# A change to a kernel

A Trainium2 kernel in raw Bass. Each change is traced through the code before it is run; then its result is given, and at the end why.

## The inputs

From the reference program:

~~~python
D_MODEL = 1024
BATCH = 1
SEQ = 256
DEPTH = 1
GRID_W = 64
CTX_LEN = 256
NORM_EPS = 1e-6
N_MOD = 6
NA_HEADS = 16
NA_HEAD_DIM = 64
NA_WIDTH = NA_HEADS * NA_HEAD_DIM
NA_KH = 8
NA_KW = 16
ROPE_BASE = 10000.0
SSD_WIDTH = 2 * D_MODEL
SSD_HEAD_DIM = 64
SSD_HEADS = SSD_WIDTH // SSD_HEAD_DIM
SSD_GROUPS = 4
SSD_STATE = 128
SSD_CONV = 5
SSD_CHUNK = 128
SSD_XBC = SSD_WIDTH + 2 * SSD_GROUPS * SSD_STATE
N_EXPERTS = 16
EXPERT_FF = 2048
EC_CAPACITY_FACTOR = 2
IN_COLS = 3 * NA_WIDTH + SSD_WIDTH + SSD_XBC + 2 * SSD_HEADS + 2 * D_MODEL
DEPTH_2 = 2
HEAD_DIM = 64
A_HEADS = 4
A_VDIM = 2 * HEAD_DIM
B_HEADS = 8
B_BRANCHES = ((128, 1), (512, 4), (2048, 16))
B_BLOCK = 128
C_HEADS = 16
C_Q_RANK = 384
C_KV_RANK = 256
C_NOPE = 64
C_ROPE = 32
C_VDIM = 64
C_SCALE = (C_NOPE + C_ROPE) ** -0.5
IDX_HEADS = 8
IDX_DIM = 64
IDX_ROPE = 32
TOPK_MAX = 256
Q_BLOCK = 128
D_FF = 4 * D_MODEL
PLE_DIM = 256
ROPE_THETA = 10000.0
EPS = 1e-6
N_EVEN = (DEPTH_2 + 1) // 2
F32 = jnp.float32
def setup_inputs(seed=0):
    out = dict(first_inputs(seed))
    for name, value in second_inputs(seed + 1).items():
        if name != "x":
            out[name + "_2"] = value
    return out
def setup_inputs(seed=0):
    import zlib
    import numpy as np
    out = dict(_drawn_inputs(seed))
    spreads = {}
    factors = {'norm_post_ffn': 3.268,
     'na_rpb': 7.136,
     'ssd_d_skip': 4.442,
     'g_cq_2': 2.743,
     'g_ckv_2': 5.435}
    for name, (base, spread) in spreads.items():
        noise = np.random.default_rng([zlib.crc32(name.encode()), seed]).standard_normal(out[name].shape)
        drawn = base * np.exp(spread * noise) if base else spread * noise
        out[name] = jnp.asarray(drawn.astype(out[name].dtype))
    for name, factor in factors.items():
        out[name] = (out[name] * factor).astype(out[name].dtype)
    return out
~~~

## The kernel

This version passes the check below. Parts that the changes do not touch are left out, as marked.

~~~python
from contextlib import ExitStack
import numpy as np
import concourse.bass as bass
from concourse import mybir
F32 = mybir.dt.float32
F32R = mybir.dt.float32r
ALU = mybir.AluOpType
ACT = mybir.ActivationFunctionType
AX = mybir.AxisListType
P = 128
L = 256
TT = L // P
D = 1024
KT = D // P
# ... lines 15 to 21 left out
SSD_W, SSD_HEADS, SSD_G, SSD_N, CONV = 2048, 32, 4, 128, 5
# ... lines 23 to 26 left out
C_HEADS, CQ, CKV, CROPE, CNOPE = 16, 384, 256, 32, 64
# ... lines 28 to 34 left out
LAM_INIT = 0.2
# ... lines 36 to 47 left out
def constants():
# ... lines 49 to 80 left out
    tab = np.stack([na[0] * s, na[1] * s, na[0], na[1], ab[0] * s, ab[1] * s, ab[0], ab[1],
# ... lines 82 to 97 left out
def layouts(v):
# ... lines 99 to 110 left out
    pc = [col(a["b_ada"][0])] + [col(a["norm_" + n][0]) for n in ("pre_mix", "post_mix", "pre_ffn", "post_ffn")]
# ... lines 112 to 163 left out
def build(nc, d, out):
    es = ExitStack()
    with es:
# ... lines 167 to 183 left out
        tab = late[:, 3 * D:4 * D].rearrange("p (i l) -> p i l", l=L)
# ... lines 185 to 195 left out
        lam = sb("lam", [P, 8])
        sT = sb("sT", [P, KT, 32 + 2 * (ADA_SET - 1)])
        small = sb("small", [P, 64])
        epsc = sb("epsc", [P, 1])
        bank = [es.enter_context(nc.psum_tensor(f"bank{i}", [P, 512], F32)) for i in range(8)]
# ... lines 201 to 204 left out
        def tb(name):
            return (tab_na if name.startswith("na") else tab)[:, TAB.index(name) % 4, :]
        def pc(name, i, n=1):
            return pcol[:, PCOL[name] + i:PCOL[name] + i + n]
        ident, ones = cm("ident"), cm("ones")
# ... lines 210 to 229 left out
        gemm_ready, gemm_freed = sem("gemm_ready"), sem("gemm_freed")
        rows_ready = sem("rows_ready")
        dve_step, act_step, pool_step = sem("dve_step"), sem("act_step"), sem("pool_step")
# ... lines 233 to 237 left out
        sq_done, std_done, xn_done, tr_ready = (sem(n) for n in ("sq_done", "std_done", "xn_done", "tr_ready"))
        post_squared, post_gained, post_std, x_done, norm_std, norm_done, turn_ready, hn_made = (sem(n) for n in (
# ... lines 240 to 246 left out
        def stepper(eng, s):
            def link(ins):
                counts[id(s)] = counts.get(id(s), 0) + 1
                ins.then_inc(s, 1)
                eng.wait_ge(s, counts[id(s)])
            return link
# ... lines 253 to 262 left out
        GROUP, groups = {}, 0
        for name, n in ([(f"{t}{h}", 4) for h in (0, 1) for t in "qkv"] + [("dt", 1)]
                        + [(f"{t}{g}", n) for g in range(SSD_G) for t, n in (("xs", 4), ("bc", 2), ("z", 4))]
                        + [("gates", 16), ("na", 8), ("ssd", 8)]
                        + [("aq", 4), ("ak", 4), ("av", 2), ("bq", 4), ("bk", 4), ("bv", 2), ("up0", 32), ("ple0", 4)]
# ... lines 268 to 272 left out
        SPLIT = []
        def chunk(name, src, kt, n, released=None, split=False):
            if released is None:
                used[0] += 1
                released = (chunk_used, used[0])
            CHUNK[name] = len(chunks)
            NAME_OF[len(chunks)] = name
            chunks.append((src, kt, n, released))
            if split:
                assert kt * n <= SLOT // 2
                SPLIT.append(name)
        def ada_chunk(i):
            chunk(f"ada{i}", d["w_ada"][0, i], KT, 512, (ada_ready, i + 1))
        for i in range(ADA_FIRST):
# ... lines 287 to 293 stand in the diff
        def narrow_chunk(name, src, n, group_end):
            chunk(name, src, KT, n, (gemm_ready, group_end), True)
        for h in (0, 1):
            for i, t in enumerate("qkv"):
                if t == "v":
                    token_chunks(f"v{h}", d["w_in_v"], h, GROUP[f"v{h}"] + 4)
                else:
# ... lines 301 to 311 left out
        for u in range(4):
            for k in range(2):
                chunk(f"ssd_{u}{k}", d["w_ssd"][k, u], KT, 256, (gemm_ready, GROUP["ssd"] + 2 * u + 2) if k else None, True)
        ROWS = {}
        nrows = [0]
        def rows_chunks(name, w, split=False):
            ROWS[name] = nrows[0]
            nrows[0] += 4
            for h in range(2):
                for u in range(1 + split):
                    n = D // (1 + split)
                    chunk(f"{name}{h}{u}", w[u, h], n // P, 512,
# ... lines 324 to 369 left out
        def slot(name):
            c = CHUNK[name]
            _, kt, n, _ = chunks[c]
            return ring[:, c % SLOTS, 0:kt * n].rearrange("p (t n) -> p t n", t=kt)
        hi_made, lo_made = sem("hi_made"), sem("lo_made")
        def halves_of(name, memory):
            c = CHUNK[name]
            _, kt, n, _ = chunks[c]
            return [memory[:, c % SLOTS, i * SLOT // 2:i * SLOT // 2 + kt * n] for i in range(2)]
        def split_upper(act, name):
            c = CHUNK[name]
            act.wait_ge(slot_full[c % SLOTS], slot_count(c))
            act.copy(halves_of(name, ring_parts)[1], halves_of(name, ring)[0]).then_inc(hi_made, 1)
        def split_lower(dve, name):
            lo, hi = halves_of(name, ring_parts)
            dve.wait_ge(hi_made, SPLIT.index(name) + 1)
            dve.tensor_tensor(lo, halves_of(name, ring)[0], hi, ALU.subtract).then_inc(lo_made, 1)
        PIECE = 512
        def split_lower_pool(pool, name):
            lo, hi = halves_of(name, ring_parts)
            whole = halves_of(name, ring)[0]
            _, kt, n, _ = chunks[CHUNK[name]]
            pool.wait_ge(hi_made, SPLIT.index(name) + 1)
            for c in range(0, kt * n, PIECE):
                ins = pool.tensor_tensor(lo[:, c:c + PIECE], whole[:, c:c + PIECE], hi[:, c:c + PIECE], ALU.subtract)
            ins.then_inc(lo_made, 1)
# ... lines 396 to 399 left out
        def split_chunk(pe, name):
            _, kt, n, _ = chunks[CHUNK[name]]
            pe.wait_ge(lo_made, SPLIT.index(name) + 1)
            lo, hi = (x.rearrange("p (t n) -> p t n", t=kt) for x in halves_of(name, ring_parts))
# ... lines 404 to 410 left out
        def wait_chunk(pe, name):
            c = CHUNK[name]
            pe.wait_ge(slot_full[c % SLOTS], slot_count(c))
        def feat_groups(pe, name, blocks, rows, t0, t1, first, n_groups, ready=None):
            for i in range(n_groups):
                n, block = first + i, blocks + i
                w = split_chunk(pe, name if name in CHUNK else f"{name}_{block // 2}")
                c = block % 2 * P
                if n >= 4:
                    pe.wait_ge(gemm_freed, n - 3)
                for k in range(KT):
                    if ready is not None and i == 0:
                        ready(pe, k)
                    last = product3(pe, bank[n % 4][:, 0:t1 - t0], [x[:, k, c:c + P] for x in w], [x[:, k, t0:t1] for x in rows],
                                    k == 0, k == KT - 1)
                last.then_inc(gemm_ready, 1)
# ... lines 427 to 464 left out
        def rows_product(pe, name, rows, before_last):
            for t in range(TT):
                for h in range(2):
# ... lines 468 to 471 left out
                    w = slot(f"{name}{h}0")
# ... lines 473 to 488 left out
        MERGE, EXPERTS, ATTENTION, MLP, PLE, LATENT = range(6)
        POSTED, NORMED = [0, 1, 2, 3, 5, 6], [0, 1, 2, 4, 5]
        x_halves = [[xres[:, t, 512 * h:512 * h + 512] for h in range(2)] for t in range(TT)]
        hn = work[:, 0:KT * L].rearrange("p (k l) -> p k l", k=KT)
        xnm = work[:, KT * L:KT * L + TT * D].rearrange("p (t n) -> p t n", t=TT)
        AFTER_N = KT * L + TT * D
        hn_parts = parts_in_work("hn_parts", [P, 2, AFTER_N // L, L], 0)
        hn_hi, hn_lo = (hn_parts[:, i, 0:KT, :] for i in range(2))
        def root_of_rows(act, halves, junk, c, done, squared=None, first=0):
            link = stepper(act, act_step)
            for h, (ready, n, src) in enumerate(halves):
                act.wait_ge(ready, n)
                square = act.activation(junk[h], src, ACT.Square, accum_out=small[:, c + h:c + h + 1])
                if squared is None:
                    link(square)
                else:
                    square.then_inc(squared, 1)
                    act.wait_ge(squared, first + h + 1)
# ... lines 507 to 515 stand in the diff
            dve.wait_ge(x_done, 4 * end + 2 * t + 2)
            dve.wait_ge(norm_std, 2 * NORMED.index(end) + t + 1)
            link(dve.reciprocal(small[:, c:c + 1], small[:, c - 1:c]))
            for h in range(2):
                dve.tensor_scalar(xnm[:, t, 512 * h:512 * h + 512], x_halves[t][h], small[:, c:c + 1], None, ALU.mult).then_inc(norm_done, 1)
        def turn_bank(end, t, j):
            if end in (PLE, PLE + 3):
                return bank[4 + 2 * t + j]
            if end in (MLP, MLP + 3) and t == 1:
                return bank[(3, 0)[j]]
            return bank[2 * t + j]
        def halves_turned(end):
            def ready(pe, k):
                if k % 4 == 0:
                    wait_turned(pe, end, 3 + k // 4)
            return ready
        def wait_turned(pe, end, n):
# ... lines 533 to 539 stand in the diff
                    pe.wait_ge(x_done, 4 * end + 2 * t + j + 1)
                    src = xres[:, t, :]
                for k in range(4):
                    last = pe.transpose(turn_bank(end, t, j)[:, k * P:(k + 1) * P], src[:, (4 * j + k) * P:(4 * j + k + 1) * P], ident)
                last.then_inc(turn_ready, 1)
        def turned_tile(dve, end, t, mul=None, parts=False, lower=None):
            link = stepper(dve, dve_step)
            lower = hn_lo if lower is None else lower
            for j in range(2):
                dve.wait_ge(turn_ready, 4 * end + 2 * t + j + 1)
                dst = hn[:, 4 * j:4 * j + 4, t * P:(t + 1) * P]
                src = turn_bank(end, t, j)[:, :].rearrange("p (k q) -> p k q", k=4)
                if mul is None and parts:
                    hi, lo = (x[:, 4 * j:4 * j + 4, t * P:(t + 1) * P] for x in (hn_hi, gate_lo))
                    link(dve.tensor_copy(hi, src))
                    dve.tensor_tensor(lo, src, hi, ALU.subtract).then_inc(hn_made, 1)
                    continue
                if mul is None:
                    dve.tensor_copy(dst, src).then_inc(hn_made, 1)
                    continue
                m = mul[:, 4 * j:4 * j + 4].unsqueeze(2).broadcast_to([P, 4, P])
                if not parts:
                    dve.tensor_tensor(dst, src, m, ALU.mult).then_inc(hn_made, 1)
                    continue
                link(dve.tensor_tensor(hn_hi[:, 4 * j:4 * j + 4, t * P:(t + 1) * P], src, m, ALU.mult))
                for k in range(4):
                    i = 4 * j + k
                    ins = dve.scalar_tensor_tensor(lower[:, i, t * P:(t + 1) * P], src[:, k, :], mul[:, i:i + 1],
                                                   hn_hi[:, i, t * P:(t + 1) * P], ALU.mult, ALU.subtract)
                ins.then_inc(hn_made, 1)
        def post_act(act, end, ready, counts_of, junk, t):
            root_of_rows(act, [(ready, counts_of[2 * t + h], bank[4 + 2 * t + h][:, :]) for h in range(2)],
                         [junk[:, 2 * t + h, :] for h in range(2)], 32 + 8 * t, post_std, post_squared, 4 * POSTED.index(end) + 2 * t)
        def close_attention_act(act, l, end, ready, counts_of, junk):
# ... lines 574 to 587 left out
        def gained(dve, end, tmp, t, h):
            dve.wait_ge(post_squared, 4 * POSTED.index(end) + 2 * t + h + 1)
            dve.tensor_tensor(tmp[:, 2 * t + h, :], bank[4 + 2 * t + h][:, :], grow[:, 512 * h:512 * h + 512], ALU.mult).then_inc(post_gained, 1)
        def residual(dve, end, tmp, t):
            link = stepper(dve, dve_step)
            c = 36 + 8 * t
            dve.wait_ge(post_std, 2 * POSTED.index(end) + t + 1)
            link(dve.reciprocal(small[:, c:c + 1], small[:, c - 1:c]))
            dve.wait_ge(post_gained, 4 * POSTED.index(end) + 2 * t + 2)
            for h in range(2):
                x = x_halves[t][h]
                dve.scalar_tensor_tensor(x, tmp[:, 2 * t + h, :], small[:, c:c + 1], x, ALU.mult, ALU.add).then_inc(x_done, 1)
        def close_dve(dve, end, tmp, mul=None, parts=False, together=False, before_last=None):
            for h in range(2):
                gained(dve, end, tmp, 0, h)
            residual(dve, end, tmp, 0)
            if end in NORMED and not together:
                norm_dve(dve, end, 0)
            gained(dve, end, tmp, 1, 0)
            if not together:
                turned_tile(dve, end, 0, mul, parts)
            gained(dve, end, tmp, 1, 1)
            residual(dve, end, tmp, 1)
            if together:
                norm_dve(dve, end, 0)
                norm_dve(dve, end, 1)
                turned_tile(dve, end, 0, mul, parts)
            elif end in NORMED:
                norm_dve(dve, end, 1)
            if before_last is not None:
                before_last(dve)
            turned_tile(dve, end, 1, mul, parts)
# ... lines 620 to 636 left out
        x_taken, ctx_taken, x_made, ctx_made = sem("x_taken"), sem("ctx_taken"), sem("x_made"), sem("ctx_made")
        mul1_ready, first_halves = sem("mul1_ready"), sem("first_halves")
        def first_root(act, i):
            act.wait_ge(sq_done, 2 * i + 2)
            act.activation(small[:, 8 + 2 * i:10 + 2 * i], small[:, 2 * i:2 * i + 2], ACT.Sqrt, bias=epsc[:, :], scale=1.0 / D).then_inc(std_done, 1)
        def first_norm(dve, i, src, xn):
# ... lines 643 to 645 left out
            for t in range(TT):
                dve.tensor_scalar(xn[:, t, :], src[:, t, :], small[:, 16 + 2 * i + t:17 + 2 * i + t], None, ALU.mult).then_inc(xn_done, 1)
        def turn_rows(pe, xn, g, b):
# ... lines 649 to 652 left out
            last.then_inc(tr_ready, 1)
        def upper_rows(act, i, k):
            act.activation(hT_hi[:, k, i * L:(i + 1) * L], (xT, cT)[i][:, k, :], ACT.Identity,
                           bias=(mod, modc)[i][:, k:k + 1], scale=mul1[:, i, k:k + 1]).then_inc(upper_made, 1)
# ... lines 657 to 659 left out
        def lower_rows(eng, i, k, made):
            eng.wait_ge(whole_made, KT * i + k + 1)
            eng.wait_ge(upper_made, KT * i + k + 1)
            eng.tensor_tensor(hT_lo[:, k, i * L:(i + 1) * L], (x_whole, c_whole)[i][:, k, :], hT_hi[:, k, i * L:(i + 1) * L],
                              ALU.subtract).then_inc(made, 1)
        def ada_act(act):
# ... lines 666 to 670 left out
            for t in range(TT):
                act.activation(xn_x[:, t, :], x_early[:, t, :], ACT.Square, accum_out=small[:, t:t + 1]).then_inc(sq_done, 1)
            first_root(act, 0)
            act.wait_ge(slot_full[CHUNK["q0_0"] % SLOTS], slot_count(CHUNK["q0_0"]))
            hi, whole = halves_of("q0_0", ring_parts)[1], halves_of("q0_0", ring)[0]
            act.copy(hi[:, 0:1024], whole[:, 0:1024]).then_inc(first_halves, 1)
            act.copy(hi[:, 1024:2048], whole[:, 1024:2048]).then_inc(hi_made, 1)
            act.wait_ge(mul1_ready, 1)
            for k in range(KT):
                act.wait_ge(x_taken, k // 2 + 1)
# ... lines 681 to 683 left out
        def ctx_square(act, t):
            act.wait_ge(ctx_in, 16)
            act.activation(xn_c[:, t, :], ctx[:, t, :], ACT.Square, accum_out=small[:, 2 + t:3 + t]).then_inc(sq_done, 1)
        def take_ctx(act, g):
            act.wait_ge(tr_ready, 4 + g + 1)
            act.copy(cT[:, 2 * g:2 * g + 2, :], bank[6 + g % 2][:, :].rearrange("p (k l) -> p k l", k=2)).then_inc(ctx_taken, 1)
# ... lines 690 to 694 left out
        def ada_pool(pool):
            lo, hi = halves_of("q0_0", ring_parts)
            whole = halves_of("q0_0", ring)[0]
            pool.wait_ge(hi_made, 1)
            for c in range(1024, 2048, PIECE):
                ins = pool.tensor_tensor(lo[:, c:c + PIECE], whole[:, c:c + PIECE], hi[:, c:c + PIECE], ALU.subtract)
            ins.then_inc(first_halves, 1)
            for k in range(KT):
                lower_rows(pool, 1, k, ctx_made)
            pool.wait_ge(x_made, KT)
# ... lines 705 to 722 left out
        def ada_pe(pe):
# ... lines 724 to 727 left out
            for g in range(4):
                if g == 3:
                    pe.wait_ge(x_taken, 1)
# ... lines 731 to 735 left out
        def ada_dve(dve):
# ... lines 737 to 744 left out
            for g in range(4):
                dve.wait_ge(tr_ready, g + 1)
                dve.tensor_copy(xT[:, 2 * g:2 * g + 2, :], bank[5 + g % 3][:, :].rearrange("p (k l) -> p k l", k=2)).then_inc(x_taken, 1)
            dve.wait_ge(ada_ready, ADA_FIRST)
            dve.tensor_copy(ada_rows, bank[0][:, :]).then_inc(ada_copied, 1)
            lo, hi = halves_of("q0_0", ring_parts)
            dve.wait_ge(first_halves, 1)
            dve.tensor_tensor(lo[:, 0:1024], halves_of("q0_0", ring)[0][:, 0:1024], hi[:, 0:1024], ALU.subtract).then_inc(lo_made, 1)
# ... lines 753 to 756 left out
            dve.scalar_tensor_tensor(mul1[:, 0, :], mod[:, 8:16], 1.0, pc("pre_mix", 0, 8), ALU.add, ALU.mult).then_inc(mul1_ready, 1)
            dve.wait_ge(mul1_ready, 1)
            dve.wait_ge(x_taken, 4)
# ... lines 760 to 765 left out
            dve.scalar_tensor_tensor(mul1[:, 1, :], modc[:, 8:16], 1.0, pc("pre_mix", 0, 8), ALU.add, ALU.mult).then_inc(mul1_ready, 1)
# ... lines 767 to 789 left out
        def grow_pool_in(pool, i, gdiag):
            for h in range(2):
                pool.tensor_tensor(gdiag[:, 4 * h:4 * h + 4, :], ident.unsqueeze(1).broadcast_to([P, 4, P]),
                                   gain[:, i, 4 * h:4 * h + 4].unsqueeze(2).broadcast_to([P, 4, P]), ALU.mult).then_inc(gdiag_ready, 1)
        def grow_pe(pe, i, gdiag):
            pe.wait_ge(gdiag_ready, 2 * i + 2)
            for h in range(2):
                pe.matmul(bank[4 + h][:, :], ones, gdiag[:, 4 * h:4 * h + 4, :], start=True, stop=True).then_inc(grow_ready, 1)
        def grow_out(copy, eng, i):
            for h in range(2):
                eng.wait_ge(grow_ready, 2 * i + h + 1)
                copy(grow[:, 512 * h:512 * h + 512], bank[4 + h][:, :]).then_inc(grow_in, 1)
# ... lines 802 to 812 left out
        def rope_act(act, group, extra=None):
            n = rope_n["act"]
            rope_n["act"] += 1
            act.wait_ge(gemm_ready, group + 1)
# ... lines 817 to 822 left out
            act.copy(raw[:, n % 2, :], gemm_bank(group)[:, 0:L]).then_inc(gemm_freed, 1)
        def rope_pe(pe, group, swap):
            n = rope_n["pe"]
            rope_n["pe"] += 1
            pe.wait_ge(gemm_freed, group + 1)
            if n >= 2:
                pe.wait_ge(swap_freed, n if 8 <= n < 16 else n - 1)
            pe.matmul(swap_bank(n)[:, 0:L], cm(swap), raw[:, n % 2, :], start=True, stop=True).then_inc(swap_ready, 1)
        def roped_groups(pe, name, rows, t1, swap, between, ready=None, extra={}):
            n = GROUP[name]
            for b in range(4):
                feat_groups(pe, name, b, rows, 0, t1, n + b, 1, ready if b == 0 else None)
                if b:
                    rope_pe(pe, n + b - 1, swap)
                if b in extra:
                    extra[b](pe)
            between()
            rope_pe(pe, n + 3, swap)
        def rope_dve(dve, cos, sin, outs):
            link = stepper(dve, dve_step)
            n = rope_n["dve"]
            rope_n["dve"] += 1
            dve.wait_ge(swap_ready, n + 1)
            if n:
                dve.wait_ge(rope_done, n)
            link(dve.tensor_tensor(rp[:, 0, :], raw[:, n % 2, :], cos, ALU.mult))
            dve.tensor_tensor(rp[:, 1, :], swap_bank(n)[:, 0:L], sin, ALU.mult).then_inc(swap_freed, 1)
            dve.wait_ge(swap_freed, n + 1)
            for i, (dst, p0, p1) in enumerate(outs):
                ins = dve.tensor_tensor(dst, rp[p0:p1, 0, :], rp[p0:p1, 1, :], ALU.add)
                if i < len(outs) - 1:
                    link(ins)
            ins.then_inc(rope_done, 1)
# ... lines 856 to 861 left out
        class Attention:
# ... lines 863 to 874 left out
            together = 2
# ... lines 876 to 899 left out
        def att_dve(dve, A, after, lam_of=None, between={}):
            link = stepper(dve, dve_step)
            n = A.units * A.parts
            def bias(i):
# ... lines 904 to 906 left out
                if i >= SOFT:
                    dve.wait_ge(att_probs, A.first + (i - SOFT) // A.parts + 1)
# ... lines 909 to 940 left out
        def att_act(act, A, turned_free, between={}):
            n = A.units * A.parts
            for step in range(n + TURN):
# ... lines 944 to 946 left out
                if i < n:
# ... lines 948 to 951 left out
                    act.activation(s, s, ACT.Exp, bias=stat[:, LEAST, j:j + 1], scale=-1.0, accum_out=stat[:, TOTAL, j:j + 1]).then_inc(att_exp, 1)
# ... lines 953 to 964 left out
        def head_values(A, v, PT, heads, causal, first, store, banks=(4, 5)):
# ... lines 966 to 1023 left out
        def first_queries(pe):
# ... lines 1025 to 1028 left out
            def parts(name):
                lo, hi = (v.rearrange("p (t n) -> p t n", t=KT) for v in halves_of(name, ring_parts))
                return hi, lo
            hi, lo = parts("q0_0")
# ... lines 1033 to 1049 left out
            hi, lo = parts("q0_1")
# ... lines 1051 to 1711 left out
        def ssd_dve(dve):
# ... lines 1713 to 1717 left out
            def convolve(g, b):
# ... lines 1719 to 1725 left out
                for k in range(1, CONV):
                    ins = dve.scalar_tensor_tensor(c, x[:, :, k:k + L], pc("conv_w", m * CONV + k), c, ALU.mult, ALU.add)
# ... lines 1728 to 1746 left out
            def weight(g, i):
# ... lines 1748 to 1756 left out
                for dr in range(2):
                    h = slice(32 * dr + GH * g, 32 * dr + GH * g + GH)
                    if i < 2:
                        ins = dve.tensor_tensor(per_head(xdt[:, dr, i, :]), src, spread(dtv[:, i, h]), ALU.mult)
                        if dr == 0:
                            link(ins)
                    else:
                        ins = dve.tensor_tensor(per_head(xw[:, dr, i - 2, :]), src, spread(wctx[:, i - 2, h]), ALU.mult)
                        ins.then_inc(xw_done, 1)
                if i >= 2:
                    dve.wait_ge(xw_done, 4 * g + 2 * (i - 1))
                    ins = dve.drain()
# ... lines 1769 to 1781 left out
            def add_carried(g):
                for dr in range(2):
                    for t in range(TT):
# ... lines 1785 to 1787 left out
                        ins = dve.tensor_tensor(yoff[:, t, :], yoff[:, t, :], yo2, ALU.add)
# ... lines 1789 to 1950 left out
        tmp5 = work[:, r5.at:r5.at + 4 * 512].rearrange("p (j n) -> p j n", j=4)
# ... lines 1952 to 2071 left out
        def route_dve(dve):
# ... lines 2073 to 2110 left out
            def picks(half):
                experts = slice(HALF * half, HALF * half + HALF)
                for t in range(TT):
                    dve.tensor_tensor(pick5[:, t, experts], code[:, t, experts].unsqueeze(2).broadcast_to([P, HALF, CAP]),
                                      numbers.unsqueeze(1).broadcast_to([P, HALF, CAP]), ALU.is_equal).then_inc(place_pick_ready, 1)
# ... lines 2116 to 2214 left out
        def expert_act(act, e, e2):
# ... lines 2216 to 2218 left out
            act.copy(hidT[:, e2, :], bank[2][:, :]).then_inc(hid_copied, 1)
# ... lines 2220 to 2222 left out
            act.copy(yo[:, e2, :], bank[3][:, :]).then_inc(yo_done, 1)
# ... lines 2224 to 2272 left out
        tab_in, pT_in = sem("tab_in"), sem("pT_in")
# ... lines 2274 to 2306 left out
        def take_ple(act, l, i):
            t, h = i // 2, i % 2
            act.wait_ge(pp_ready, 4 * l + i + 1)
            act.copy(ppl[:, t, 512 * h:512 * h + 512], ple_bank(i)[:, :]).then_inc(pp_taken, 1)
        def mlp_pe(pe, l):
            for i in range(UPS):
                w = split_chunk(pe, f"up{l}{i}")
                for b in range(2):
# ... lines 2315 to 2318 left out
                    for k in range(KT):
                        if i == 0 and b == 0 and k % 4 == 0:
                            wait_turned(pe, (ATTENTION, LATENT)[l], 3 + k // 4)
                        hi, lo = (x[:, k, b * P:(b + 1) * P] for x in w)
# ... lines 2323 to 2351 left out
        def mlp_act(act, l):
            units = units_of(l)
            split_upper(act, units[SPLIT_EARLY])
            def round_hid(m):
                act.wait_ge(hid_squared, 2 * UPS * l + m + 1)
                act.copy(hid_hi[:, m, :], hid_s[:, m % HID_BUFS, :]).then_inc(hid_rounded, 1)
            for i in range(UPS):
                for m in (2 * i, 2 * i + 1):
# ... lines 2360 to 2363 left out
                    act.copy(hid_s[:, m % HID_BUFS, :], bank[n % 4][:, L:2 * L]).then_inc(hid_crossed, 1)
# ... lines 2365 to 2378 left out
        def mlp_dve(dve, l):
            units = units_of(l)
            dve.wait_ge(lo_made, SPLIT.index(units[SPLIT_EARLY]))
            split_lower(dve, units[SPLIT_EARLY])
            def lower_hid(m):
                dve.wait_ge(hid_rounded, 2 * UPS * l + m + 1)
                dve.tensor_tensor(hid_lo[:, m, :], hid_s[:, m % HID_BUFS, :], hid_hi[:, m, :], ALU.subtract).then_inc(hid_made, 1)
# ... lines 2386 to 2419 left out
        def load_grow(pool, i):
            pool.wait_ge(x_done, 4 * (EXPERTS, ATTENTION, MLP, LATENT)[i] + 4)
            pool.dma_start(grow[:, :], d["g_post"][i:i + 1, :].partition_broadcast(P).rearrange("q o n -> q (o n)")).then_inc(grow_loaded, 16)
# ... lines 2423 to 2463 left out
        def ple_dve(dve, l):
            link = stepper(dve, dve_step)
            for t in range(TT):
# ... lines 2467 to 2474 left out
                if l == 0:
                    if t == 1:
                        split_lower(dve, "cin0_1")
# ... lines 2478 to 2484 left out
        q_ab = {t: r6.take(4, L) for t in "ab"}
        k_ab = {t: r6.take(4, L) for t in "ab"}
        v_ab = {t: r6.take(TT, 512) for t in "ab"}
        s_ab, pr_ab = r6.take(SOFT, L), r6.take(4, L)
        PT = r6.take(2, 2, TT, P)
        first_map = r6.take(L)
        oA, squared_a = r6.take(8, P), r6.take(P)
        obT = r6.take(KT, L)
        sub = r6.take(4, 8)
        lam_sub_sum, lam_sub_root, av_ready, av_stored, sub_done, sub_ready, sub_out = (sem(n) for n in (
            "lam_sub_sum", "lam_sub_root", "av_ready", "av_stored", "sub_done", "sub_ready", "sub_out"))
# ... lines 2496 to 2499 left out
        SETS0, UNITS0, OUT0 = counted["sets"], counted["units"], counted["values"] // 2
        counted["sets"] += 2 * STEPS
        counted["units"] += STEPS_A + 2 * (STEPS - STEPS_A)
        counted["values"] += 2 * (STEPS - STEPS_A)
        def place_of_step(s):
            return ("a", s // 2, s % 2) if s < STEPS_A else ("b", (s - STEPS_A) // 2, s % 2)
        def units_to(s):
# ... lines 2507 to 2529 stand in the diff
                        rope_act(act, GROUP[t + m] + b)
                        if b % 2:
                            ab_split(split_upper, act, f"{t}{m}_{b // 2}")
                if t == "a":
                    for i in range(TT):
# ... lines 2535 to 2554 stand in the diff
                for b in range(4):
                    rope_dve(dve, tb("ab_kc"), tb("ab_ks"), [(k_ab[t][:, b, :], 0, 128)])
                    if b % 2:
                        ab_split(split_lower, dve, f"{t}k_{b // 2}")
                for u in range(2):
                    ab_split(split_lower, dve, f"{t}v_{u}")
        def ab_att_pe(pe):
            def scores(s):
# ... lines 2563 to 2571 left out
                for i in range(2):
                    half = slice(64 * i, 64 * i + 64)
                    pe.matmul(bank[i][:, 0:w], q_ab[t][half, blk, qt * P:(qt + 1) * P], k_ab[t][half, blk, 0:w],
                              start=True, stop=True).then_inc(att_scores, 1)
            def turn(s):
# ... lines 2577 to 2580 left out
                for i in range(1 if t == "a" else 2):
                    for k in range(qt + 1):
                        last = pe.transpose(bank[2][:, L * i + k * P:L * i + (k + 1) * P], pr_ab[:, soft_slot(s, i), k * P:(k + 1) * P], ident)
# ... lines 2584 to 2656 left out
        def ab_att_act(act):
# ... lines 2658 to 2664 left out
            def copy_turned(s):
# ... lines 2666 to 2673 left out
                act.copy(PT[:, s % 2, 0:sides, 0:qt + 1, :], src[:, 0:sides, 0:qt + 1, :]).then_inc(att_copied, sides)
            def store(s):
                t, blk, qt = place_of_step(s)
                if t == "a":
                    act.wait_ge(av_ready, s + 1)
                    act.copy(oA[:, s, :], bank[3][:, 0:P]).then_inc(av_stored, 1)
                    return
                act.wait_ge(att_out, OUT0 + s - STEPS_A + 1)
                act.copy(obT[:, 4 + blk, qt * P:(qt + 1) * P], bank[3][:, 0:P]).then_inc(att_stored, 1)
            for s in range(STEPS + 3):
# ... lines 2684 to 2691 left out
                if s == 10:
                    act.wait_ge(lam_sub_sum, 3)
                    act.activation(sub[:, 1, :], sub[:, 0, :], ACT.Sqrt, bias=epsc[:, :], scale=1.0 / P).then_inc(lam_sub_root, 1)
                if s == 12:
                    for r in range(2):
                        act.wait_ge(sub_ready, r + 1)
                        act.activation(obT[:, 2 * r:2 * r + 2, :], bank[6 + r][:, :].rearrange("p (i l) -> p i l", i=2), ACT.Copy,
                                       scale=pc("sub", 0)).then_inc(sub_out, 1)
            split_upper(act, units_of(0)[0])
# ... lines 2701 to 2706 stand in the diff
                if s >= 2:
                    dve.wait_ge(att_probs, units_to(s - 1))
                for i in range(2):
                    j = soft_slot(s, i)
                    dve.wait_ge(att_scores, SETS0 + 2 * s + i + 1)
                    dve.tensor_tensor_reduce(out=s_ab[:, j, 0:w], in0=bank[i][:, 0:w], in1=mask_of("ab".index(t), qt), scale=-1.0, scalar=3e38,
                                             op0=ALU.add, op1=ALU.min, accum_out=stat[:, LEAST, j:j + 1]).then_inc(att_biased, 1)
            def probs(s):
# ... lines 2715 to 2720 left out
                link(dve.reciprocal(stat[:, SHARE, j:j + 2], stat[:, TOTAL, j:j + 2]))
# ... lines 2722 to 2726 left out
                link(dve.tensor_tensor(stat[:, SHARE, j + 1:j + 2], stat[:, SHARE, j + 1:j + 2], lam[:, 5:6], ALU.mult))
                dve.scalar_tensor_tensor(pr_ab[:, j, 0:w], s_ab[:, j + 1, 0:w], stat[:, SHARE, j + 1:j + 2], first_map[:, 0:w],
                                         ALU.mult, ALU.add).then_inc(att_probs, 1)
            def square_a(s):
                dve.wait_ge(av_stored, s + 1)
                ins = dve.tensor_tensor_reduce(out=squared_a, in0=oA[:, s, :], in1=oA[:, s, :], scale=1.0, scalar=0.0,
                                               op0=ALU.mult, op1=ALU.add, accum_out=sub[:, 0, s:s + 1])
                if s == STEPS_A - 1:
                    ins.then_inc(lam_sub_sum, 1)
            def scale_a():
                dve.wait_ge(lam_sub_root, 2)
                link(dve.reciprocal(sub[:, 2, :], sub[:, 1, :]))
                link(dve.tensor_scalar(sub[:, 3, :], sub[:, 2, :], 1.0 - LAM_INIT, None, ALU.mult))
                dve.tensor_tensor(oA, oA, sub[:, 3, :].unsqueeze(2).broadcast_to([P, 8, P]), ALU.mult).then_inc(sub_done, 1)
# ... lines 2741 to 2781 left out
        AC.together = 1
# ... lines 2783 to 2791 left out
            turned_tile(dve, PLE, t, pc("mix_pre2", 8, 8), True, cin_lo)
# ... lines 2793 to 2883 left out
        def c_act(act):
            link = stepper(act, act_step)
            junk = acc.rearrange("p t l -> p (t l)")
            def latent_root(t, j):
# ... lines 2888 to 2890 left out
                act.activation(stc[:, 4 + 2 * j + t:5 + 2 * j + t], stc[:, 2 * j + t:2 * j + t + 1], ACT.Sqrt, bias=epsc[:, :],
                               scale=1.0 / n).then_inc(c_std, 1)
            def round_latent(i):
                act.wait_ge(ct_ready, i + 1)
                gain = pc("cq", i) if i < 3 else pc("ckv", i - 3)
                act.activation(latT_hi[:, i, :], latent_bank(i)[:, 0:L], ACT.Copy, scale=gain).then_inc(lat_rounded, 1)
            for i, (c, t) in enumerate(((1, 0), (0, 0), (0, 1), (1, 1))):
# ... lines 2898 to 2900 left out
                act.copy(cct[:, t, 512 * c:512 * c + w], bank[n % 4][:, 0:w]).then_inc(gemm_freed, 1)
# ... lines 2902 to 2916 left out
            for n in range(2 * IDX_HEADS):
# ... lines 2918 to 2924 left out
                if n % 2:
# ... lines 2926 to 2929 left out
                    act.copy(k_c[64:128, 2 * b + 1, :], bank[g % 4][64:128, 0:L]).then_inc(gemm_freed, 1)
            split_upper(act, "uq_1")
            for i in range(4):
# ... lines 2933 to 2935 left out
                act.copy(v_c[:, t, 512 * h:512 * h + 512], bank[n % 4][:, :]).then_inc(gemm_freed, 1)
            split_upper(act, "uq_2")
            for h in range(C_HEADS):
# ... lines 2939 to 2942 left out
                act.copy(q_c[:, h, :], bank[n % 4][:, 0:L]).then_inc(gemm_freed, 1)
# ... lines 2944 to 2946 left out
        def c_pool(pool):
            pool.wait_ge(lo_made, SPLIT.index(C_LOWERED[0]))
            for name in C_LOWERED:
                split_lower_pool(pool, name)
            pool.wait_ge(tab_in, 48)
            for h in range(C_HEADS):
                pool.wait_ge(gemm_freed, GROUP["uq"] + h + 1)
                pool.tensor_tensor(q_c[:, h, :], q_c[:, h, :], tb(("cq_even", "cq_odd")[h % 2]), ALU.mult).then_inc(q_rotated, 1)
        def c_dve(dve):
            link = stepper(dve, dve_step)
            def turned_block(i):
                b = latent_bank(i)
                dve.wait_ge(ct_ready, i + 1)
                if i < 5:
                    gain = pc("cq", i) if i < 3 else pc("ckv", i - 3)
                    dve.wait_ge(lat_rounded, ROUNDED_ROWS + i + 1)
                    ins = dve.scalar_tensor_tensor(latT_lo[:, i, :], b[:, 0:L], gain, latT_hi[:, i, :], ALU.mult, ALU.subtract)
                elif i == 6:
                    for odd in range(2):
                        p = slice(64 - 64 * odd, 128 - 64 * odd)
                        ins = dve.tensor_copy(k_c[p, odd:C_HEADS:2, :], b[p, 0:L].unsqueeze(1).broadcast_to([64, C_HEADS // 2, L]))
                        if not odd:
                            link(ins)
                else:
                    ins = dve.tensor_copy(kiT, b[:, 0:L])
                ins.then_inc(ct_out, 1)
            r0 = CQ + CKV
            def rotate_keys(t):
# ... lines 2975 to 2985 left out
                dve.tensor_copy(kr[:, 2:4, :], cct[:, t, r0 + 64:r0 + 96].unsqueeze(1).broadcast_to([P, 2, 32])).then_inc(c_rot, 1)
# ... lines 2987 to 3005 left out
            dve.wait_ge(tab_in, 48)
            for h in range(IDX_HEADS):
# ... lines 3008 to 3014 left out
                dve.tensor_tensor(qi[:, h, :], bank[g % 4][:, 0:L], tb("ci"), ALU.mult).then_inc(gemm_freed, 1)
# ... lines 3016 to 3032 left out
            dve.wait_ge(lo_made, SPLIT.index("uq_3"))
# ... lines 3034 to 3041 left out
        def _(sp):
            sp.dma_start(cc, d["cc"]).then_inc(first_in, 16)
            sp.dma_start(ident, d["cst"][:, 0:P]).then_inc(first_in, 16)
            def load(c):
                src, kt, n, _ = chunks[c]
# ... lines 3047 to 3049 left out
            for c in range(FE):
# ... lines 3051 to 3056 left out
                elif c == CHUNK["q0_1"]:
                    sp.dma_start(tab_na, d["tab"][:, 0:4, :]).then_inc(tables_in, 16)
# ... lines 3059 to 3070 left out
            def load_first_expert():
# ... lines 3072 to 3082 left out
                sp.wait_ge(x_done, 4 * MERGE + 4)
# ... lines 3084 to 3108 left out
        def _(pe):
# ... lines 3110 to 3122 left out
            for l in range(2):
                if l == 0:
                    for t in range(TT):
                        turn_tile(pe, EXPERTS, t)
# ... lines 3127 to 3133 left out
        def _(act):
# ... lines 3135 to 3138 left out
            end_stage(act, "act")
            att_act(act, NA[1], NA[1].hooks[2], each_step(ssd_ahead_act))
            end_stage(act, "act")
            ssd_act(act)
            merge_act(act)
            route_act(act)
            experts_act(act)
# ... lines 3146 to 3157 stand in the diff
                    c_act(act)
                mlp_act(act, l)
                ple_act(act, l)
        @block.vector
        def _(dve):
            ada_dve(dve)
            first_half_dve(dve)
            att_dve(dve, NA[0], NA[0].hooks[1], between=each_step(second_half_dve))
            second_rest_dve(dve)
            end_stage(dve, "dve")
            att_dve(dve, NA[1], NA[1].hooks[1], between=each_step(ssd_ahead_dve))
            end_stage(dve, "dve")
            ssd_dve(dve)
            merge_dve(dve)
            route_dve(dve)
# ... lines 3173 to 3179 stand in the diff
                    c_dve(dve)
                mlp_dve(dve, l)
                ple_dve(dve, l)
        @block.gpsimd
        def _(pool):
            ada_pool(pool)
            na_bias_pool(pool, 0, 0, 8)
            na_bias_pool(pool, 1, 0, BIASES)
            end_stage(pool, "pool")
            na_bias_pool(pool, 1, BIASES, 8)
            end_stage(pool, "pool")
            ssd_pool(pool)
# ... lines 3192 to 3203 stand in the diff
                else:
                    ple_pool(pool, 1)
                    c_pool(pool)
                split_early_pool(pool, l)
                load_grow(pool, 2 * l + 1)
def kernel(**inputs):
    import concourse.bacc as bacc
# ... lines 3211 to 3218 left out
~~~

## The check

Each version is built for the chip and then run in the instruction-level simulator with its race detector on. The run must end, and the outputs must be finite and agree with the reference within bounds. A version can fail by a data race, a semaphore race, a deadlock, NaN or inf, wrong values, a read of memory that it has not written, or a refusal by the build. The simulator fills memory that was never written with NaN and refuses most reads of bytes that still belong to an earlier tile.

## Change 1, to the kernel above

~~~diff
--- before.py
+++ after.py
@@ -287,7 +287,7 @@
             ada_chunk(i)
         def feature_chunks(name, w, first, n, group):
             for u in range(n):
-                chunk(f"{name}_{u}", w[0, first + u], KT, 256, (gemm_ready, group + 2 * u + 2), True)
+                chunk(f"{name}_{u}", w[0, first + u], KT, 256, (gemm_ready, group + 2 * u + 2), f"{name}_{u}" != "aq_0")
         def token_chunks(name, w, h, group_end):
             for u in range(2):
                 chunk(f"{name}_{u}", w[u, h], 4, 512, (gemm_ready, group_end) if u else None, True)
@@ -507,9 +507,11 @@
                 if h == 0:
                     link(act.activation(small[:, c + 2:c + 3], small[:, c:c + 1], ACT.Identity, bias=epsc[:, :], scale=1.0 / D))
             act.activation(small[:, c + 3:c + 4], small[:, c + 1:c + 2], ACT.Sqrt, bias=small[:, c + 2:c + 3], scale=1.0 / D).then_inc(done, 1)
-        def norm_act(act, end, t):
+        def norm_act(act, end, t, junk=None):
             root_of_rows(act, [(x_done, 4 * end + 2 * t + h + 1, x_halves[t][h]) for h in range(2)],
-                         [xnm[:, t, 512 * h:512 * h + 512] for h in range(2)], 48 + 8 * t, norm_std)
+                         [xnm[:, t, 512 * h:512 * h + 512] if junk is None else junk for h in range(2)], 48 + 8 * t, norm_std)
+        def root_of_tile(t):
+            return small[:, 52 + 8 * t:53 + 8 * t]
         def norm_dve(dve, end, t):
             link = stepper(dve, dve_step)
             c = 52 + 8 * t
@@ -533,7 +535,7 @@
             pe.wait_ge(hn_made, 4 * (end - 1) + n)
         def turn_tile(pe, end, t):
             for j in range(2):
-                if end in NORMED and (end, t) != (MERGE, 1):
+                if end in NORMED and end != EXPERTS and (end, t) != (MERGE, 1):
                     pe.wait_ge(norm_done, 4 * NORMED.index(end) + 2 * t + j + 1)
                     src = xnm[:, t, :]
                 else:
@@ -2507,23 +2509,83 @@
             return UNITS0 + s + max(0, s - STEPS_A)
         def soft_slot(s, i):
             return 2 * (s % 2) + i
+        whole_x = xnm.rearrange("p t (k l) -> p (t k) l", l=L)
+        X_BY_DVE, X_BY_ACT, TURNED_ROWS = 4, KT, 8
+        def first_aq_pe(pe):
+            n = GROUP["aq"]
+            wait_chunk(pe, "aq_0")
+            w = slot("aq_0")
+            for b in range(2):
+                pe.wait_ge(gemm_freed, n + b - 3)
+                for k in range(KT):
+                    if b == 0 and k % 4 == 0:
+                        pe.wait_ge(x_taken, X_BY_DVE + k // 4 + 1)
+                        pe.wait_ge(x_made, X_BY_ACT + k // 4 + 1)
+                    last = pe.matmul(bank[(n + b) % 4][:, 0:L], w[:, k, b * P:(b + 1) * P], whole_x[:, k, :], start=k == 0, stop=k == KT - 1)
+                last.then_inc(gemm_ready, 1)
+            rope_pe(pe, n, "swap32")
+            pe.wait_ge(norm_done, 4 * NORMED.index(EXPERTS) + 4)
+            for t in range(TT):
+                last = pe.matmul(bank[7][:, t * P:(t + 1) * P], ones, PT[:, 0, 0, t, :], start=True, stop=True)
+            last.then_inc(tr_ready, 1)
+            def parts_made(pe, k):
+                if k % 4 == 0:
+                    pe.wait_ge(hn_made, 4 * (EXPERTS - 1) + 2 * (k // 4) + 2)
+            for b in (2, 3):
+                feat_groups(pe, "aq", b, (hn_hi, hn_lo), 0, L, n + b, 1, parts_made if b == 2 else None)
+                rope_pe(pe, n + b - 1, "swap32")
+            rope_pe(pe, n + 3, "swap32")
         def ab_proj_pe(pe):
             for t in "ab":
                 for m in "qk":
-                    roped_groups(pe, t + m, (hn_hi, hn_lo), L, "swap32", lambda: None, halves_turned(EXPERTS) if t + m == "aq" else None)
+                    if t + m == "aq":
+                        first_aq_pe(pe)
+                    else:
+                        roped_groups(pe, t + m, (hn_hi, hn_lo), L, "swap32", lambda: None)
                 if t == "a":
                     token_groups(pe, "av", (hn_hi, hn_lo), TT, GROUP["av"])
         def take_rows(act, t, i):
             n = GROUP[t + "v"] + i
             act.wait_ge(gemm_ready, n + 1)
-            act.copy(v_ab[t][:, i, :], (bank[6 + i] if t == "b" else bank[n % 4])[:, :]).then_inc(gemm_freed, 1)
+            act.wait_ge(norm_done, 4 * NORMED.index(EXPERTS) + 4)
+            act.activation(v_ab[t][:, i, :], (bank[6 + i] if t == "b" else bank[n % 4])[:, :], ACT.Copy, scale=root_of_tile(i)).then_inc(gemm_freed, 1)
         def ab_split(split, eng, name):
             if CHUNK[name] + 3 <= CHUNK["bv_1"]:
                 split_after(split, eng, name)
+        def first_tile_act(act):
+            for j in range(2):
+                act.wait_ge(turn_ready, 4 * EXPERTS + j + 1)
+                for k in range(4):
+                    last = act.activation(whole_x[:, 4 * j + k, 0:P], turn_bank(EXPERTS, 0, j)[:, k * P:(k + 1) * P], ACT.Copy,
+                                          scale=pc("mix_pre2", 4 * j + k))
+                last.then_inc(x_made, 1)
+        def close_experts_dve(dve):
+            for t in range(TT):
+                for h in range(2):
+                    gained(dve, EXPERTS, tmp5, t, h)
+                residual(dve, EXPERTS, tmp5, t)
+            for j in range(2):
+                dve.wait_ge(turn_ready, 4 * EXPERTS + 2 + j + 1)
+                dve.tensor_tensor(whole_x[:, 4 * j:4 * j + 4, P:L], turn_bank(EXPERTS, 1, j)[:, :].rearrange("p (k q) -> p k q", k=4),
+                                  pc("mix_pre2", 4 * j, 4).unsqueeze(2).broadcast_to([P, 4, P]), ALU.mult).then_inc(x_taken, 1)
+        def part_x(dve, j):
+            link = stepper(dve, dve_step)
+            dve.wait_ge(x_made, X_BY_ACT + j + 1)
+            dve.wait_ge(x_taken, X_BY_DVE + j + 1)
+            whole, hi, lo = (x[:, 4 * j:4 * j + 4, :] for x in (whole_x, hn_hi, hn_lo))
+            link(dve.tensor_copy(hi, whole))
+            dve.tensor_tensor(lo, whole, hi, ALU.subtract).then_inc(hn_made, 2)
+        def scale_rows_dve(dve):
+            link = stepper(dve, dve_step)
+            dve.wait_ge(norm_std, 2 * NORMED.index(EXPERTS) + 2)
+            link(dve.reciprocal(small[:, 52:61:8], small[:, 51:60:8]))
+            for t in range(TT):
+                ins = dve.tensor_scalar(PT[:, 0, 0, t, :], ident, root_of_tile(t), None, ALU.mult)
+                if t == 0:
+                    link(ins)
+            ins.then_inc(norm_done, 4)
         def ab_proj_act(act):
             split_upper(act, "ak_0")
-            act.wait_ge(lam_sub_sum, 2)
-            act.activation(lam[:, 2:4], lam[:, 0:2], ACT.Exp).then_inc(lam_sub_root, 1)
             for t in "ab":
                 for m in "qk":
                     for b in range(4):
@@ -2535,20 +2597,26 @@
                         take_rows(act, "a", i)
                 for u in range(2):
                     ab_split(split_upper, act, f"{t}v_{u}")
+            act.wait_ge(lam_sub_sum, 2)
+            act.activation(lam[:, 2:4], lam[:, 0:2], ACT.Exp).then_inc(lam_sub_root, 1)
         def ab_proj_dve(dve):
             link = stepper(dve, dve_step)
+            dve.wait_ge(lo_made, SPLIT.index("aq_1"))
+            split_lower(dve, "aq_1")
+            part_x(dve, 0)
+            scale_rows_dve(dve)
+            part_x(dve, 1)
             hv = heads[:, 128:SKIP0].rearrange("p (i d) -> p i d", i=4)
             for i in range(2):
                 dve.tensor_tensor_reduce(out=oA[:, i, 0:HD], in0=hv[:, 2 * i, :], in1=hv[:, 2 * i + 1, :], scale=1.0, scalar=0.0,
                                          op0=ALU.mult, op1=ALU.add, accum_out=lam[:, i:i + 1]).then_inc(lam_sub_sum, 1)
-            dve.wait_ge(lo_made, SPLIT.index("ak_0"))
+            dve.wait_ge(tr_ready, TURNED_ROWS + 1)
+            dve.wait_ge(tab_in, 32)
+            link(dve.tensor_tensor(tab[:, :, :], tab[:, :, :], bank[7][:, 0:L].unsqueeze(1).broadcast_to([P, 4, L]), ALU.mult))
+            rope_dve(dve, tb("ab_qc"), tb("ab_qs"), [(q_ab["a"][:, 0, :], 0, 128)])
             split_lower(dve, "ak_0")
-            dve.wait_ge(tab_in, 32)
-            dve.wait_ge(lam_sub_root, 1)
-            link(dve.tensor_tensor(lam[:, 4:5], lam[:, 2:3], lam[:, 3:4], ALU.subtract))
-            link(dve.tensor_scalar(lam[:, 5:6], lam[:, 4:5], -1.0, -LAM_INIT, ALU.mult, ALU.add))
             for t in "ab":
-                for b in range(4):
+                for b in range(t == "a", 4):
                     rope_dve(dve, tb("ab_qc"), tb("ab_qs"), [(q_ab[t][:, b, :], 0, 128)])
                     if b % 2:
                         ab_split(split_lower, dve, f"{t}q_{b // 2}")
@@ -2701,6 +2769,9 @@
             close_attention_act(act, 0, ATTENTION, rows_ready, [ROWS["o0"] + j + 1 for j in range(4)], tmp_o)
         def ab_att_dve(dve):
             link = stepper(dve, dve_step)
+            dve.wait_ge(lam_sub_root, 1)
+            link(dve.tensor_tensor(lam[:, 4:5], lam[:, 2:3], lam[:, 3:4], ALU.subtract))
+            link(dve.tensor_scalar(lam[:, 5:6], lam[:, 4:5], -1.0, -LAM_INIT, ALU.mult, ALU.add))
             def bias(s):
                 t, blk, qt = place_of_step(s)
                 w = causal_w(qt)
@@ -3146,12 +3217,12 @@
             for l in range(2):
                 if l == 0:
                     act.activation(small[:, 20:21], epsc[:, :], ACT.Sqrt)
-                    split_upper(act, "aq_0")
                     for t in range(TT):
                         post_act(act, EXPERTS, scattered, [4 + 4 * NE + j + 1 for j in range(4)], tmp5, t)
+                    first_tile_act(act)
+                    split_upper(act, "aq_1")
                     for t in range(TT):
-                        norm_act(act, EXPERTS, t)
-                    split_upper(act, "aq_1")
+                        norm_act(act, EXPERTS, t, obT[:, 0:2, :])
                     ab_proj_act(act)
                     ab_att_act(act)
                 else:
@@ -3173,7 +3244,7 @@
             experts_dve(dve)
             for l in range(2):
                 if l == 0:
-                    close_dve(dve, EXPERTS, tmp5, pc("mix_pre2", 0, 8), parts=True, together=True)
+                    close_experts_dve(dve)
                     ab_proj_dve(dve)
                     ab_att_dve(dve)
                 else:
@@ -3192,12 +3263,10 @@
             route_pool(pool)
             for l in range(2):
                 if l == 0:
-                    split_lower_pool(pool, "aq_0")
-                    split_lower_pool(pool, "aq_1")
+                    load_grow(pool, 0)
                 else:
                     load_grow(pool, 2)
                 if l == 0:
-                    load_grow(pool, 0)
                     pool.wait_ge(rope_done, rope_n["dve"])
                     ple_pool(pool, 0)
                     pool.dma_start(tab[:, 0:3, :], d["tab"][:, 8:11, :]).then_inc(tab_in, 16)
~~~

### Trace

**Step 1. The diff, hunk by hunk.**
- `feature_chunks`: `aq_0` leaves `SPLIT`, so later indices for `hi_made` and `lo_made` drop by one.
- `norm_act`: takes an optional `junk`. `root_of_tile(t)` names `small` columns 52 and 60.
- `turn_tile`: for EXPERTS it waits on `x_done` and transposes `xres` into banks 0 to 3.
- New `first_aq_pe`, `first_tile_act`, `close_experts_dve`, `part_x`, `scale_rows_dve`: they touch `whole_x` (the bytes of `xnm`), `hn_hi`, `hn_lo`, `PT`, banks 0 to 3 and 7, and `x_taken`, `x_made`, `tr_ready`, `norm_done`, `hn_made`.
- `take_rows`: scales values by the row root.
- `ab_proj_act`, `ab_proj_dve`, `ab_att_dve`: the lambda work moves; `tab` is multiplied by bank 7.
- Act, vector and gpsimd blocks: new order; the Pool splits of `aq_0` and `aq_1` go; `load_grow(pool, 0)` comes earlier.

**Step 2. Split counts.** `aq_0` is no longer split by ACT or Pool. ACT runs `split_upper(act, "aq_1")`, then `ak_0`. DVE waits `lo_made >= SPLIT.index("aq_1")`, then does `aq_1` and later `ak_0` in its own order. The weights of `aq_0` are read whole through `slot("aq_0")` after `wait_chunk`. Its release `(gemm_ready, group + 2)` is met by the two increments at b = 0 and b = 1. The counts agree.

**Step 3. Semaphore bases.** `x_made` ended at KT = 8, as `pool.wait_ge(x_made, KT)` shows, so `X_BY_ACT` = 8 is right. `x_taken` took four increments (g = 0..3), so `X_BY_DVE` = 4. `tr_ready` reached 4 for x and 4 for ctx, so the ninth is `TURNED_ROWS + 1`. `norm_done` gets 4 at once, where four single increments stood. `hn_made` gets 2 twice, again 4 in all, and `parts_made` waits for +2 and +4. Later users of these counters keep their bases.

**Step 4. Does `whole_x` overlap the parts?** `ring` and `ring_parts` share element indices in `halves_of`, so parts have four-byte elements. `hn_parts` is [P, 2, 16, 256], so `hn_hi` is words 0..2047 and `hn_lo` words 4096..6143. `xnm` is words 2048..4095. There is no overlap, so `part_x` may read `whole_x` while writing both.

**Step 5. Which banks hold the turned x?** For EXPERTS, `turn_bank` returns `bank[2 * t + j]`:
- t = 0, j = 0: bank 0, read by ACT
- t = 0, j = 1: bank 1, read by ACT
- t = 1, j = 0: bank 2, read by DVE
- t = 1, j = 1: bank 3, read by DVE

The reader of bank 1 is the second trip of `first_tile_act`: four activations from `turn_bank(EXPERTS, 0, 1)`, with `x_made` reaching 10 on the last.

**Step 6. Which bank does the first query group write?** `first_aq_pe` writes `bank[(n + b) % 4]` with n = `GROUP["aq"]`. From the printed list: q, k, v twice at 4 gives 24; dt makes 25; four groups of 4 + 2 + 4 make 65; gates 81; na 89; ssd 97. So n = 97 if the left-out loop adds the counts plainly, and b = 0 writes bank 1, b = 1 bank 2.

**Step 7. Is bank 1 read before b = 0, k = 0 writes it?** At k = 0 the waits are:
- `gemm_freed >= 94`: earlier groups only.
- `x_taken >= 5`: DVE has read bank 2.
- `x_made >= 9`: ACT has read bank 0, the j = 0 trip.

Then `pe.matmul(bank[1][:, 0:L], ..., start=True)` issues. The wait for `x_made >= 10` stands at k = 4 of the same group, after four matmuls have already written bank 1. ACT may still be reading columns 0..511 of bank 1.

**Step 8. Does another path order it?** DVE reaches `x_taken` = 5 through `gained`, `residual` and `turn_ready` of tile 1. These rest on `post_squared` and `post_std`, which ACT signals in `post_act`, before `first_tile_act`. The tile 1 transposes on PE wait only for `x_done`. `wait_chunk` concerns a weight load. Nothing carries the fact that ACT's j = 1 activations have ended. In the old code the same position waited `hn_made` for 3 trips, which included t = 0, j = 1, so bank 1 was covered; the new half-by-half wait lost that cover.

The damage is concrete: the start matmul can overwrite columns 0..255, blocks k = 4 and 5 of tile 0. The Trainium skill's PSUM page says a TensorE write beside a ScalarE read of one bank and quadrant is a collision that the hardware does not arbitrate. In typical timing ACT probably finishes first, since tile 1's residual is still running on DVE, but nothing enforces it.

**Step 9. The b = 1 group.** It writes bank 2, read by DVE before `x_taken` = 5. Group b = 2 goes to bank 3, after `part_x` and hence after `x_taken` = 6. Group b = 3 goes to bank 0, read before `x_made` = 9. Only bank 1 is exposed.

**Step 10. Bank 7.** The matmul with `ones` waits `norm_done`, which follows DVE's last `gained` and, through `norm_std`, ACT's `post_act`. Both old readers of bank 7 are done. `swap_bank` is left out, so its banks cannot be compared.

**Step 11. Values.** The root is a factor per token. Queries and keys take it through the four tables in `tab`, since the rotation is linear; values take it as a per-partition scale in `take_rows`. `ones` times the diagonal of roots gives the root of each token along the free axis in every partition. `link` separates the table product from `rope_dve`. The arithmetic holds.

**Step 12. Hang check.** PE's rope of group n needs ACT's `rope_act`, which follows `norm_act` and the `ak_0` split, none waiting on PE past group n. DVE's `scale_rows_dve` needs `norm_std`, which ACT gives once `x_done` is complete. The lambda exponent waits for sums DVE makes before its first rope. No cycle appears in the printed lines. The place of `obT`, now junk for the squares, against `tmp5` depends on unseen region offsets.

**Step 13. Weighing.** Deadlock, counts and values close. What stays open is PE's write of bank 1 at b = 0, k = 0 against ACT's read of bank 1 for j = 1, ordered only by the wait at k = 4. A race detector that follows semaphores should report it even if the timing is kind. The forecast is a data race on PSUM bank 1; the remaining doubt is the left-out group loop, which fixes 97 mod 4.

Verdict before the run: it fails with a data race (chance of passing: 22 in 100).

### Result

The version failed with a data race.

~~~text
PsumBankConflict: PSUM bank conflict (core 0): PE WRITE(bank1) and the earlier Activation READ(bank1) both use PSUM bank 1, partitions 0-31, and nothing orders them: the earlier instruction is Activation instruction #600 and engine PE is only synchronized with Activation instructions through #596.
Prior Instruction I-10260 : ACT Activation out=[dt.float32@work_set+3840:[[29120, 128], [1, 128]]] in=[dt.float32@bank1_set+384:[[512, 128], [1, 128]], 0, dt.float32@pcol_set+247:[[278, 128], [1, 1]], 0] func=ActivationFunctionType.Copy  update:S[x_made]++1
Current Instruction I-5251 :  PE Matmult wait:S[x_made]>=9 out=[dt.float32@bank1_set:[[512, 128], [1, 256]]] in=[dt.float32@work_set+2048:[[29120, 128], [1, 256]], dt.float32@ring_set+4096:[[16384, 128], [1, 128]]] start_tensor_calc=True stop_tensor_calc=False tile_size=(128, 128) tile_position=(0, 0) 
~~~

## Trying a fix

Step 7 found this: the PE write of `bank1` waits only for `x_made` >= 9, and Activation #600, which reads it, lies past the known #596. A repair can put both ACT trips before k = 0; raising that wait to 10 keeps the DVE half-by-half wait.

~~~diff
--- before.py
+++ after.py
@@ -2521,5 +2521,5 @@
                     if b == 0 and k % 4 == 0:
                         pe.wait_ge(x_taken, X_BY_DVE + k // 4 + 1)
-                        pe.wait_ge(x_made, X_BY_ACT + k // 4 + 1)
+                        pe.wait_ge(x_made, X_BY_ACT + 2)
                     last = pe.matmul(bank[(n + b) % 4][:, 0:L], w[:, k, b * P:(b + 1) * P], whole_x[:, k, :], start=k == 0, stop=k == KT - 1)
                 last.then_inc(gemm_ready, 1)
~~~

The tenth `x_made` comes on ACT's last activation from bank 1, so the `start` matmul follows all four. ACT's second trip needs only `turn_ready`, whose transposes PE has already issued, so no cycle arises and no count changes. The other three query banks are covered already. What could still appear is a fault hidden behind this one: the junk in `obT` against `tmp5`, or `swap_bank`, neither of whose places is printed. Chance of passing: 79 in 100.

The patched version passed the check.

The run confirms the order on bank 1 and shows no further fault; the patched version was not run on a chip. The patch cures the fault. It gives up the overlap of the first four matmuls with ACT's j = 1 trip, since k = 0 to 3 need only the j = 0 data. With the group opening in bank 1, which ACT's j = 1 trip reads, the tenth `x_made` is no more order than needed. At k = 4 the same wait is already met.

## Why change 1 failed

What orders a PE write must cover the last earlier read by another engine in the bank and partitions that it writes, as well as the data that the matmul reads. For b = 0, `x_made` 9 and `x_taken` 5 together covered the data of k = 0 to 3, while the bank was free only at the next count of `x_made`. In the passing kernel, `halves_turned` waited for `3 + k // 4` on `hn_made`, which covered both tile 0 halves before k = 0. An overlap on a chip would raise an error and mostly give wrong data; how likely one is was not measured.

The trace in hindsight. Step 7 decided it. Recounted: 24 + 1 + 40 + 16 + 8 + 8 = 97, and 97 % 4 = 1, the bank reported, which settles the remainder that the left-out group loop had left open.

Step 9 holds. For j = 0, `part_x` waits only for `x_taken` 5, but `close_experts_dve` stands before it in DVE's in-order queue, so the read of bank 3 that raises `x_taken` to 6 comes before the `hn_made` that group b = 2 awaits at k = 0. PE itself had also waited for 6 at b = 0, k = 4.

Step 8's typical timing was a guess. The swap banks in step 10 and the `obT` place in step 12 rested on left-out lines; the run of the patched version reported no fault at either.

To carry over. When one wait on a whole tile is split into waits per half, list for each matmul the bank it writes and check that what is ordered before its first write, by a wait there or by another path and not by a later wait in the same group, covers every earlier reader of that bank.
